# A change to a kernel

A Trainium2 kernel in raw Bass. Each change is traced through the code before it is run; then its result is given, and at the end why.

## The inputs

From the reference program:

~~~python
D_MODEL = 1024
BATCH = 1
SEQ = 1024
DEPTH = 1
D_MIX = D_MODEL
SSM_WIDTH = D_MIX // 2
SSM_GROUP = 16
SSM_GROUPS = SSM_WIDTH // SSM_GROUP
SSM_STATE = 64
MLA_HEADS = 4
QK_NOPE = 128
QK_ROPE = 64
QK_DIM = QK_NOPE + QK_ROPE
V_HEAD = 128
MLA_WIDTH = MLA_HEADS * V_HEAD
Q_LORA = 256
KV_LORA = 128
PLE_DIM = 256
ROPE_THETA = 10000.0
Q_BLOCK = 128
LN_EPS = 1e-5
RMS_EPS = 1e-6
DT_MIN = 1e-3
DT_MAX = 1e-1
MAX_POS_OFFSET = 4096
DEEPNORM_ALPHA = (2 * DEPTH) ** 0.25
DEEPNORM_BETA = (8 * DEPTH) ** -0.25
IN_SPLITS = (SSM_WIDTH, SSM_WIDTH, Q_LORA, KV_LORA, QK_ROPE, MLA_WIDTH)
D_IN = sum(IN_SPLITS)
IN_SPLIT_POINTS = tuple(int(v) for v in np.cumsum(IN_SPLITS)[:-1])
GRID_W = 64
HEAD_DIM = 64
N_HEADS_DIL = 8
N_HEADS_NA = 8
WIDTH_DIL = N_HEADS_DIL * HEAD_DIM
WIDTH_NA = N_HEADS_NA * HEAD_DIM
DIL_PATTERNS = ((128, 1), (512, 4), (2048, 16))
QUERY_BLOCK = 64
NA_ROWS_MAX = 8
NA_COLS = 16
T5_BUCKETS = 32
T5_MAX_DISTANCE = 1024
D_FF = 2816
CONV_WIDTH = 3
def setup_inputs(seed=0):
    out = dict(first_inputs(seed))
    for name, value in second_inputs(seed + 1).items():
        if name != "x":
            out[name + "_2"] = value
    return out
def setup_inputs(seed=0):
    import zlib
    import numpy as np
    out = dict(_drawn_inputs(seed))
    spreads = {}
    factors = {'a_re': 64.0,
     'a_im': 64.0,
     'log_dt': 64.0,
     'b_re': 64.0,
     'b_im': 64.0,
     'c_re': 64.0,
     'c_im': 64.0,
     'b_glu': 8.0,
     'q_norm_g': 8.0,
     'kv_norm_g': 8.0,
     'g_mix_2': 8.0,
     'g_ffn_2': 3.758,
     'conv_b_2': 8.0,
     'g_final_2': 2.704}
    for name, (base, spread) in spreads.items():
        noise = np.random.default_rng([zlib.crc32(name.encode()), seed]).standard_normal(out[name].shape)
        drawn = base * np.exp(spread * noise) if base else spread * noise
        out[name] = __import__('jax').numpy.asarray(drawn.astype(out[name].dtype))
    for name, factor in factors.items():
        out[name] = (out[name] * factor).astype(out[name].dtype)
    return out
~~~

## The kernel

This version passes the check below. Parts that the changes do not touch are left out, as marked.

~~~python
import math
from contextlib import ExitStack
import numpy as np
import concourse.bass as bass
from concourse import mybir
F32 = mybir.dt.float32
I32 = mybir.dt.int32
F32R = mybir.dt.float32r
ALU = mybir.AluOpType
ACT = mybir.ActivationFunctionType
P = 128
SEQ = 1024
D = 1024
FT = D // P
BANK = 512
# ... lines 16 to 23 left out
STEP = P // GC
# ... lines 25 to 27 left out
HEADS2, HD = 8, 64
N_UP = 22
# ... lines 30 to 43 left out
def program(nc, t, out):
    with ExitStack() as ctx:
        sems = {}
        def S(name):
            if name not in sems:
                sems[name] = ctx.enter_context(nc.semaphore(name))
            return sems[name]
# ... lines 51 to 60 left out
        ps = ctx.enter_context(nc.psum_tensor("ps", [P, 8, BANK], F32))
        def sb(name, cols, dt=F32):
            return ctx.enter_context(nc.sbuf_tensor(f"sb_{name}", [P, cols], dt))
        def page(a, n=1, off=0):
            return cols(a * PAGE + off, (a + n) * PAGE + off)
        def pages(a, n):
            return page(a, n).rearrange("p (k t) -> p k t", k=n)
# ... lines 68 to 71 left out
        ones = sb("ones", P)
        rope_c = sb("rope_c", 2)
        eps = sb("eps", 2)
        csilu = sb("csilu", 8)
        ada = sb("ada", 48)
# ... lines 77 to 82 left out
        ada_raw = sb("ada_raw", 48)
        pick = sb("pick", P)
        def V(name, k):
            a, _ = VEC[name]
            return vec[:, a + k:a + k + 1]
        def VV(name):
            a, n = VEC[name]
            return vec[:, a:a + n]
# ... lines 91 to 119 left out
        X2, X2_SUM = pages(42, FT), page(15)
# ... lines 121 to 127 left out
        DQ, DK, DVT = pages(28, 4), pages(24, 4), pages(38, 4)
        DV = cols(12 * PAGE, 12 * PAGE + 19 * BANK).rearrange("p (s d) -> p s d", s=19)
        DTAB = [32 * PAGE, 12 * PAGE + 19 * BANK]
        DSC = [page(35), page(37), page(38)]
        DPT, DPC = 39 * PAGE, 40 * PAGE
        QN2, ONT = pages(12, 4), pages(16, 4)
# ... lines 134 to 137 left out
        NB = cols(38 * PAGE, 41 * PAGE).rearrange("p (b i v r c) -> p b i v r c", b=2, i=2, v=2, r=16)
        COLM = cols(41 * PAGE, 41 * PAGE + 24)
        VTR = pages(16, 4)
        MRG, GT = pages(20, FT), pages(38, 2)
# ... lines 142 to 148 stand in the diff
        WR_1 = rounded_pages("w_parts_1", 36, 4)
        MH, ML = rounded_pages("mix_high", (15, 46, 48, 49, 42, 43, 44, 45), 8), \
            rounded_pages("mix_low", (16, 17, 18, 19, 24, 25, 26, 27), 8)
# ... lines 152 to 156 left out
        x_spill = nc.dram_tensor("residual", (D, SEQ), F32, kind="Internal").ap()\
            .rearrange("(k p) t -> p k t", p=P)
        relb, gains, zero = sb("relb", 8), sb("gains", 16), sb("zero", 1)
# ... lines 160 to 231 left out
        def attention_dve(dve, A, bufs, items, per_turn, turns, scale, before):
            SBUF, PTB = bufs
            n, step, used = len(items), 0, 0
            for what in steps_of(items, per_turn, turns):
# ... lines 236 to 238 left out
                if isinstance(what, str):
                    _, dst, times = turns[int(what)]
# ... lines 241 to 248 left out
                if i < n:
                    bias, w = items[i][1:3]
# ... lines 251 to 277 left out
        def attention_act(act, A, bufs, items, scale):
            SBUF, PTB = bufs
            n = len(items)
            for i in range(n + LAG):
                if i < n:
# ... lines 283 to 286 left out
                    act.activation(SBUF[i % NSB][:, 0:w], SBUF[i % NSB][:, 0:w], ACT.Exp,
                                   bias=stat[:, 4 + i % 4:5 + i % 4], scale=scale,
# ... lines 289 to 325 left out
        def dl_turned(u, i):
            near = DPT + 512 * (u % 2) + 256 * i
            return two_ranges(near, DPC + 512 * (u % 4) + 256 * i - near)
        def dl_pe(pe):
            for u in range(DL_UNITS + DL_OUT):
                if u < DL_UNITS:
                    hp, b = divmod(u, 8)
                    first = dl_window(b)[0]
# ... lines 334 to 383 left out
        def dl_dve(dve):
            for u in range(DL_UNITS + DL_OUT):
                if u < DL_UNITS:
# ... lines 387 to 392 left out
                    for i in range(2):
                        k = 2 * (u % 4) + i
                        near = dl_window(b)[2]
# ... lines 396 to 410 left out
        def dl_act(act):
            for u in range(DL_UNITS + DL_OUT):
# ... lines 413 to 427 left out
                if o >= 0 and o % 4 == 3:
                    hp, half = divmod(o // 4, 2)
# ... lines 430 to 443 left out
        def na_unit(u):
            hp, m = divmod(u, 8)
            first = max(m - 1, 0)
# ... lines 447 to 515 left out
        def na_act(act):
            for u in range(NA_UNITS + OUT_LAG):
# ... lines 518 to 537 left out
                if o >= 0 and o % 4 == 3:
                    hp, half = divmod(o // 4, 2)
# ... lines 540 to 563 left out
        def tiles_to(N, k):
            names = list(NORMS)
            return sum(NORMS[x] for x in names[:names.index(N)]) + k
        def norms_to(N):
            return list(NORMS).index(N) + 1
        def centred_to(N, k):
            return (FT if N == "ln_1" else 0) + k
        def quarters(x):
            return x.rearrange("p (j t) -> p j t", j=4)
        SPREAD = ps[:, 4:8, 0:256]
        def sum_tiles(pe, bank, ones_, x, start, stop):
            for j in range(4):
                mm = pe.matmul(ps[32 * j:32 * j + 32, bank, 0:256], ones_[:, 0:32], x[:, 256 * j:256 * j + 256],
                               start=start, stop=stop)
            return mm
# ... lines 579 to 582 left out
            return mm
        def norm_pe(pe, N, kts, src, ones_, centered, T, ready=None, parts=FT):
            if centered:
                for k in range(parts):
# ... lines 587 to 593 stand in the diff
                sum_tiles(pe, 2, ones_, T[k % 2], k == 0, k == kts - 1).then_inc(S("norm_square_used"), 1)
# ... lines 595 to 604 stand in the diff
            if k == 0:
                return
            dve.wait_ge(S("norm_square"), tiles_to(N, k + 1))
            if k >= 2:
# ... lines 609 to 655 stand in the diff
        BLOCKS_WIN = 32
        B_UKV, B_UQ, B_GLU, B_PP = 32, 33, 35, 37
        B_WOUT = 39
# ... lines 659 to 665 left out
        B_UP = B_WOUT2 + 8
        B_DOWN = B_UP + 2 * N_UP
# ... lines 668 to 670 left out
        def nth(b):
            return KINDS[:b - B_WOUT].count(KINDS[b - B_WOUT])
        @block.sync
        def _(sp):
            def load(b, q, src, cols=PAGE):
                sp.dma_start(ring[:, b % RING, 0:cols], src).then_inc(S(f"w_landed{b % RING}"), 16)
            def loads(base, first, srcs):
                for j, (src, cols) in enumerate(srcs):
                    if not (isinstance(first, int) and first + j < RING):
                        sp.wait_ge(S("w_used"), first + (j - RING + 1))
# ... lines 681 to 738 left out
            for hp in range(4):
                if hp >= 2:
                    sp.wait_ge(S("na_scores_read"), 16 * (hp - 1))
                for i in range(2):
                    for r in range(16):
                        first = min(max(r - 4, 0), 8)
                        src = bass.AP(t["rpb"].tensor, (15 * (2 * hp + i) + r - first) * P + 48, [[1, 8], [P, 8], [1, 24]])
# ... lines 746 to 755 left out
                sp.wait_ge(S("norm_ready"), tiles_to("final", k + 1))
# ... lines 757 to 805 left out
            pool.wait_ge(S("norm_ready"), tiles_to("q_norm", 2))
# ... lines 807 to 874 left out
        def _(act):
# ... lines 876 to 897 left out
            def z(tile, dst, func):
                act.wait_ge(S("z_tile"), tile + 1)
                src = two(2 * (tile % 2))
                if tile < 4:
                    dst = dst.rearrange("p (s n) -> p n s", s=STEP)
                    src = src.rearrange("p (n s) -> p n s", s=STEP)
                act.activation(dst, src, func).then_inc(S("z_free"), 1)
            def ada_read(a0, n):
# ... lines 906 to 955 left out
            for m in range(4):
                act.wait_ge(S("q_tile"), m + 1)
                act.activation(QN[:, m, :], two(2 * (m % 2)), ACT.Copy).then_inc(S("q_free"), 1)
# ... lines 959 to 969 left out
            for m in range(8):
                act.wait_ge(S("pp_tile"), m + 1)
                act.activation(PP[:, m, :], two(2 * (m % 2)), ACT.Copy).then_inc(S("pp_free"), 1)
                if m % 2:
                    act.activation(MH[4 + m // 2], GM[:, m // 2, :], ACT.Copy).then_inc(S("gm_high"), 1)
            for m in range(8):
                act.wait_ge(S("u_ready"), m + 1)
                act.activation(UH[m], XN[:, m, :], ACT.Copy).then_inc(S("u_high"), 1)
            ada_read(16, 8)
            for m in range(8):
# ... lines 980 to 1009 stand in the diff
                    src = two(2 * (m % 2))
                    if m < 4 and A == "na":
                        act.activation(QN2[:, m, :].rearrange("p (m r c) -> p m r c", m=8, c=8), by_tile(src),
                                       ACT.Copy, scale=HD ** -0.5).then_inc(S("na_qk_free"), 1)
                    elif m < 4:
                        act.activation(DQ[:, m, :].rearrange("p (b r j) -> p b r j", b=8, r=4),
                                       src.rearrange("p (b j r) -> p b r j", b=8, r=4),
                                       ACT.Copy, scale=HD ** -0.5).then_inc(S("dil_qk_free"), 1)
                    else:
                        keys = K2 if A == "na" else DK
                        act.activation(keys[:, m - 4, :], src, ACT.Copy).then_inc(S(f"{A}_qk_free"), 1)
                ada_read(a0, 8)
# ... lines 1022 to 1027 stand in the diff
                act.wait_ge(S("na_v_tiles"), j + 1)
                act.activation(VTR[:, j, :].rearrange("p (m r c) -> p m r c", m=8, c=8), by_tile(two(2 * j)), ACT.Copy)\
                    .then_inc(S("na_v_act"), 1)
            qk_tiles("na", 40)
            na_act(act)
            act.wait_ge(S("na_out_read"), 8)
            for k in range(FT):
                act.activation(BH[k], OAT[:, k, :] if k < 4 else ONT[:, k - 4, :], ACT.Copy).then_inc(S("h_high"), 1)
            def merge_body(i):
                for j in range(4):
                    for half in range(2):
                        act.wait_ge(S("gate_tile"), i * 8 + (2 * j + half + 1))
                        if not (isinstance(i, int) and i == 0 and j < 1):
                            act.wait_ge(S("gate_used"), i * 4 + j)
                        act.activation(GT[:, half, :], two(2 * half), ACT.Sigmoid)\
# ... lines 1043 to 1047 left out
            act.dma_start(X3, x_spill).then_inc(S("x2_back"), 16)
            for k in range(FT):
                high(k, "gate_used", k + 1, MRG)
            act.wait_ge(S("gains_made"), 2)
            for k in range(FT):
# ... lines 1053 to 1061 stand in the diff
                        act.wait_ge(S("up_tile"), i * 4 + (2 * j + half + 1))
                        if not (isinstance(i, int) and i == 0):
                            act.wait_ge(S("ffn_ready"), i * 2 + (j - 1))
                        n = i * 2 + j
                        act.activation(UPB[:, 2 * j + half, :], two(4 * j + 2 * half), ACT.Identity,
                                       scale=one(conv, n + (2 + half) * N_UP),
                                       bias=one(conv, n + (6 + half) * N_UP)).then_inc(S("up_centre"), 1)
# ... lines 1069 to 1074 left out
            act.wait_ge(S("up_tile"), 2 * N_UP)
            act.dma_start(X4, x_spill).then_inc(S("x3_back"), 16)
            act.wait_ge(S("ffn_ready"), N_UP)
            for kk in range(2 * N_UP):
                if N_UP + 3 <= kk < N_UP + 7:
                    act.wait_ge(S("x4_ready"), kk - N_UP - 2)
                    square_act(act, "final", kk - N_UP - 3, lambda k: X4[:, k, :], TEMPS_4)
                if kk >= 2:
                    act.wait_ge(S("down_used"), kk - 1)
                act.activation(AR[kk % 2], ACTV[:, kk % N_UP, :], ACT.Copy).then_inc(S("ffn_high"), 1)
# ... lines 1085 to 1092 stand in the diff
            def link(ins):
                chain[0] += 1
                ins.then_inc(S("dve_chain"), 1)
                dve.wait_ge(S("dve_chain"), chain[0])
            def tt(o, a, b, op):
                link(dve.tensor_tensor(o, a, b, op))
            def reduce_angle(a, n):
                link(dve.tensor_scalar(n, a, 1.0 / _TWO_PI, ROUND, ALU.mult, ALU.add))
                link(dve.tensor_scalar(n, n, ROUND, None, ALU.subtract))
                for part in (TP1, TP2, TP3):
                    link(dve.scalar_tensor_tensor(a, n, -part, a, ALU.mult, ALU.add))
                link(dve.tensor_scalar(a, a, PI_IN, -PI_IN, ALU.min, ALU.max))
# ... lines 1105 to 1260 left out
            dve.wait_ge(S("norm_ready"), tiles_to("q_norm", 2))
# ... lines 1262 to 1279 left out
            for m in range(4):
# ... lines 1281 to 1285 left out
                dve.sem_inc(S("glu_used"), 1)
            dve.wait_ge(S("cm_landed"), 16)
            attention_dve(dve, "mla", BUFS_1, *mla_items(), MLA_SCALE, lambda i: None)
            for k in range(4):
                dve.wait_ge(S("gm_high"), k + 1)
                dve.tensor_tensor(ML[4 + k], GM[:, k, :], MH[4 + k].bitcast(F32), ALU.subtract).then_inc(S("gm_split"), 1)
            for m in range(8):
                dve.wait_ge(S("wo_tile"), m + 1)
                dve.scalar_tensor_tensor(XN[:, m, :], XN[:, m, :], ALPHA, two(2 * (m % 2)),
                                         ALU.mult, ALU.add).then_inc(S("u_ready"), 1)
            for k in range(8):
                dve.wait_ge(S("u_high"), k + 1)
                dve.tensor_tensor(UL[k], XN[:, k, :], UH[k].bitcast(F32), ALU.subtract).then_inc(S("u_split"), 1)
            for i in range(2):
                for j in range(4):
                    m = 4 * i + j
                    dve.wait_ge(S("pg_free"), m + 1)
                    tt(X2[:, m, :], X2[:, m, :], PP[:, m, :], ALU.mult)
                    dve.tensor_tensor(X2[:, m, :], XN[:, m, :], X2[:, m, :], ALU.add)\
                        .then_inc(S("ple_ready"), 1)
                    dve.wait_ge(S("ple_ready"), m + 1)
                    if m:
                        if m > 1:
# ... lines 1309 to 1328 stand in the diff
            for s in range(19):
                dve.wait_ge(S("dil_v_turned"), s + 1)
                dve.tensor_copy(DV[:, s, :], ps[:, 5 + s % 3, :]).then_inc(S("dil_v_ready"), 1)
# ... lines 1332 to 1340 left out
            dve.wait_ge(S("ada_read"), 5)
            tt(ada[:, 32:48], ada_raw[:, 32:48], VV("b_ada")[:, 32:48], ALU.add)
            link(dve.scalar_tensor_tensor(gains[:, 8:16], ada[:, 32:40], 1.0, VV("g_ffn"), ALU.add, ALU.mult))
            dve.sem_inc(S("gains_made"), 1)
            for k in range(FT):
                dve.wait_ge(S("h_high"), FT + k + 1)
                dve.tensor_tensor(BL[k], OAT[:, k, :] if k < 4 else ONT[:, k - 4, :], BH[k].bitcast(F32),
                                  ALU.subtract).then_inc(S("h_split"), 1)
            def merge_body(i):
                for j in range(4):
# ... lines 1351 to 1356 left out
                    dve.tensor_tensor(pg(MRG, i * 4 + j), a, b, ALU.add).then_inc(S("gate_used"), 1)
# ... lines 1358 to 1360 left out
            low(2 * FT, lambda k: MRG[:, k, :])
            dve.wait_ge(S("x2_back"), 16)
            for m in range(FT):
# ... lines 1364 to 1373 stand in the diff
                    n = i * 2 + j
                    for half in range(2):
                        y, src = UPB[:, 2 * j + half, :], two(4 * j + 2 * half)
                        dve.wait_ge(S("up_centre"), i * 4 + (2 * j + half + 1))
                        dve.scalar_tensor_tensor(y[:, 1:], src[:, :SEQ - 1],
                                                 one(conv, n + (half * N_UP)), y[:, 1:],
                                                 ALU.mult, ALU.add).then_inc(S("up_left"), 1)
                        dve.wait_ge(S("up_left"), i * 4 + (2 * j + half + 1))
                        dve.scalar_tensor_tensor(y[:, :SEQ - 1], src[:, 1:],
                                                 one(conv, n + ((4 + half) * N_UP)), y[:, :SEQ - 1],
                                                 ALU.mult, ALU.add).then_inc(S("up_taps"), 1)
# ... lines 1385 to 1388 left out
            for kk in range(2 * N_UP + 1):
                if kk in (N_UP + 1, 2 * N_UP):
# ... lines 1391 to 1393 left out
                    for j in range(4):
                        x = X4[:, 4 * g + j, :]
                        dve.scalar_tensor_tensor(x, two(2 * j), ada[:, 40 + 4 * g + j:41 + 4 * g + j], x,
                                                 ALU.mult, ALU.add).then_inc(S("x4_ready"), 1)
                if N_UP + 4 <= kk < N_UP + 8:
                    square_dve(dve, "final", kk - N_UP - 4, TEMPS_4)
                if kk < 2 * N_UP:
# ... lines 1401 to 1409 stand in the diff
                pe.wait_ge(S(f"w_landed{b % RING}"), 16 * (b // RING + 1) if q is None else q * 16 + 16)
            def tile(bank, slot, rhs, kts=FT, at=0, start=True, stop=True, k0=0, step=P, give_back=False, ready=None,
                     between=None):
                for k in range(kts):
                    if ready:
                        ready(k)
                    if between and k == kts // 2:
                        between()
                    for nt in range(2):
                        mm = pe.matmul(ps[:, bank + nt, :], ring[:, slot, at + k * step:at + k * step + P],
                                       rhs(k0 + k)[:, nt * BANK:(nt + 1) * BANK],
                                       start=start and k == 0, stop=stop and k == kts - 1)
                        if give_back and k == 0 and nt == 0:
                            mm.then_inc(S("w_used"), 1)
                return mm
            def ada_column(a, back):
                pe.wait_ge(S("ada_summed"), a + 1)
                a0, n = [x for x in ADA_STAGES if x[0] <= a][-1]
                if a == a0 and a > 0:
                    pe.wait_ge(S("ada_read"), ADA_STAGES.index((a0, n)))
# ... lines 1430 to 1439 left out
            def products(bank, w_high, w_low, high, low, give_back=None, ready=None, low_ready=None, between=None):
                late = low_ready is not None
# ... lines 1442 to 1460 left out
            def tile3(bank, slot, give_back=None, waits=None, between=None):
                ready = None if waits is None else lambda k: pe.wait_ge(S("h_split"), waits + k + 1)
                return products(bank, WR[slot], WR[2 + slot], HH, HL, give_back, ready, None, between)
            def with_ada(tiles, base, a0, done, free, rhs, ready=None):
                for m in range(*tiles):
# ... lines 1466 to 1469 left out
                    tile(2 * (m % 2), b % RING, rhs, ready=ready if m == 0 else None, give_back=m > 0,
                         between=(lambda: ada_column(a0 + m - 1, "w_used")) if m else None).then_inc(S(done), 1)
# ... lines 1472 to 1477 left out
                     lambda k: pe.wait_ge(S("norm_ready"), tiles_to("ln_emb", k + 1)))
# ... lines 1479 to 1529 left out
            pe.wait_ge(S("norm_scaled"), tiles_to("kv_norm", 1))
            norm_pe(pe, "q_norm", 2, None, ones_q[:], False, TEMPS_2)
            pe.wait_ge(S("norm_ready"), tiles_to("kv_norm", 1))
# ... lines 1533 to 1546 left out
            pe.sem_inc(S("w_used"), 1)
            pe.wait_ge(S("norm_ready"), tiles_to("q_norm", 2))
# ... lines 1549 to 1556 left out
            pe.sem_inc(S("w_used"), 1)
# ... lines 1558 to 1566 left out
            pe.sem_inc(S("w_used"), 1)
# ... lines 1568 to 1578 left out
                    pe.sem_inc(S("w_used"), 1)
# ... lines 1580 to 1584 left out
            for m in range(8):
# ... lines 1586 to 1591 left out
                if m % 4 == 3:
                    pe.wait_ge(S("pp_tile"), m + 1)
                    pe.sem_inc(S("w_used"), 1)
            def mixed(k):
                pe.wait_ge(S("gs_split" if k < 4 else "gm_split"), k % 4 + 1)
            def split_with_ada(base, a0, done, free, before, high, low, ready, low_ready=None):
                for m in range(8):
                    n = nth(base + 2 * m)
                    pe.wait_ge(S("w_split"), n + 1)
# ... lines 1601 to 1604 left out
                    products(2 * (m % 2), WR_1[n % 2], WR_1[2 + n % 2], high, low, "w_used" if m else None,
                             None if m else ready, None if m else low_ready,
                             (lambda: ada_column(a0 + m - 1, "raw_used")) if m else None).then_inc(S(done), 1)
                ada_last(a0 + 7, "raw_used", "w_used")
            split_with_ada(B_WOUT, 16, "wo_tile", "u_ready", "pp_free", MH, ML, mixed)
            split_with_ada(B_WPG, 24, "pg_tile", "pg_free", "u_ready", UH, UL, lambda k: pe.wait_ge(S("u_high"), k + 1),
                           lambda k: pe.wait_ge(S("u_split"), k + 1))
# ... lines 1612 to 1626 stand in the diff
                else:
                    bank = 5 + s % 3
                    if s < 8:
                        src = lambda j: DVT[:, j, :].rearrange("p (i x r) -> p r i x", i=2, r=4)[:, s // 2, s % 2, :]
                    else:
                        first = P * (s - 7) - 64 if s < 15 else (0, 1, 6, 7)[s - 15] * P
                        src = lambda j: DVT[:, j, first:first + P]
                for j in range(4):
                    mm = pe.transpose(ps[:, bank, j * P:(j + 1) * P], src(j), ident[:])
                mm.then_inc(S(f"{A}_v_turned"), 1)
            def qk_tiles(A, base, a0):
                sets, banks = (8, 2) if A == "na" else (19, 3)
                for m in range(8):
                    n = nth(base + 2 * m)
                    pe.wait_ge(S("w_split"), n + 1)
# ... lines 1642 to 1645 left out
                    tile3(2 * (m % 2), n % 2, "w_used" if m else None,
                          between=(lambda: ada_column(a0 + m - 1, "raw_used")) if m else None)\
# ... lines 1648 to 1676 left out
                pe.sem_inc(S("w_used"), 1)
# ... lines 1678 to 1691 left out
            for m in range(8):
# ... lines 1693 to 1697 left out
                    tile3(2 * half, n % 2, "w_used" if m or half else None).then_inc(S("gate_tile"), 1)
# ... lines 1699 to 1702 left out
                for k in range(FT):
                    if m == 0:
                        pe.wait_ge(S("h_split"), FT + k + 1)
                    for q, (w_, x_) in enumerate(((0, BH), (0, BL), (2, BH))):
                        for nt in range(2):
# ... lines 1708 to 1710 left out
                            if k == 0 and q == 0 and nt == 0:
                                mm.then_inc(S("w_used"), 1)
                mm.then_inc(S("branch_tile"), 1)
            pe.wait_ge(S("branch_tile"), 8)
            pe.sem_inc(S("w_used"), 1)
            pe.wait_ge(S("gate_free"), 16)
            pe.wait_ge(S("gate_used"), 8)
            def wo2_body(i):
                first = isinstance(i, int) and i == 0
                for j in range(4):
                    n = nth(B_WOUT2 + j)
                    pe.wait_ge(S("w_split"), i * 4 + (n + 1))
                    if not (first and j < 2):
                        pe.wait_ge(S("x3_ready"), i * 4 + (j - 1))
                    start = first and j == 0
                    tile3(2 * (j % 2), n % 2, None if start else "w_used", 2 * FT if start else None)\
                        .then_inc(S("wo2_tile"), 1)
            wo2_body(0)
            with pe.Fori(1, 2) as i:
                wo2_body(i)
# ... lines 1731 to 1748 stand in the diff
            pe.wait_ge(S("up_tile"), 2 * N_UP)
            pe.sem_inc(S("w_used"), 1)
            pe.wait_ge(S("ffn_ready"), N_UP)
            for kk in range(2 * N_UP):
                g, k = divmod(kk, N_UP)
                n = nth(B_DOWN + kk // 2)
                pe.wait_ge(S("w_split"), n + 1)
                pe.wait_ge(S("ffn_split"), kk + 1)
                for m in range(4):
                    if k == 0 and g == 1:
                        pe.wait_ge(S("x4_ready"), m + 1)
# ... lines 1760 to 1767 left out
def kernel(**inputs):
# ... lines 1769 to 1826 left out
    onehot = _np.zeros((33, 2048), _np.float32)
    onehot[bucket, _np.arange(2048)] = 1.0
    onehot[32] = _np.where(times > 0, _np.log(_np.maximum(times, 1)), MASKED)
# ... lines 1830 to 1857 left out
~~~

## The check

Each version is built for the chip and then run in the instruction-level simulator with its race detector on. The run must end, and the outputs must be finite and agree with the reference within bounds. A version can fail by a data race, a semaphore race, a deadlock, NaN or inf, wrong values, a read of memory that it has not written, or a refusal by the build. The simulator fills memory that was never written with NaN and refuses most reads of bytes that still belong to an earlier tile.

## Change 1, to the kernel above

~~~diff
--- before.py
+++ after.py
@@ -142,7 +142,7 @@
         ACTV, UPB = pages(12, N_UP), pages(38, 4)
         TEMPS_4 = (page(42), page(43), page(44))
         TEMPS_5 = (page(28), page(29), page(30))
-        HV, HV2 = pages(24, FT), pages(20, FT)
+        HV, HV2, H4 = pages(24, FT), pages(20, FT), pages(16, 4)
         X3, X4 = pages(12, FT), pages(4, FT)
         HH, HL = rounded_pages("h_high", 4, FT), rounded_pages("h_low", 42, FT)
         WR = rounded_pages("w_parts", 34, 4)
@@ -587,7 +587,7 @@
                     ready(k)
                     mm = sum_tiles(pe, 0, ones_, src(k), k == 0, k == parts - 1)
                 mm.then_inc(S("norm_mean"), 1)
-                pe.wait_ge(S("norm_mean_read"), centred_to(N, FT) // FT)
+                pe.wait_ge(S("norm_stat_read"), centred_to(N, FT) // FT)
                 spread_tiles(pe, T[2][:, 0:256]).then_inc(S("norm_mean_spread"), 1)
             for k in range(kts):
                 pe.wait_ge(S("norm_square"), tiles_to(N, k + 1))
@@ -595,10 +595,15 @@
             pe.wait_ge(S("norm_rstd"), norms_to(N))
             spread_tiles(pe, T[2][:, 256:512]).then_inc(S("norm_spread"), 1)
         SUMMED = ("rms_ffn", "final")
+        ADDED = {"rms_ffn": 7, "final": 4}
         def added_to(N, k):
-            return (FT - 1) * (1 + SUMMED.index(N)) + max(k, 1)
+            return FT - 1 + (ADDED["rms_ffn"] - 1) * SUMMED.index(N) + max(k, 1)
+        def summed_to(N, k):
+            return tiles_to("rms_ffn", 0) + SUMMED.index(N) + k - ADDED[N] + 1
         def square_act(act, N, k, src, T):
-            if k >= 2:
+            if k - 2 >= ADDED[N]:
+                act.wait_ge(S("norm_square_used"), summed_to(N, k - 2))
+            elif k >= 2:
                 act.wait_ge(S("tile_added"), added_to(N, k - 2))
             act.activation(T[k % 2], src(k), ACT.Square).then_inc(S("norm_square"), 1)
         def square_dve(dve, N, k, T):
@@ -609,47 +614,55 @@
                 dve.wait_ge(S("tile_added"), added_to(N, k - 1))
             dve.tensor_tensor(T[2], T[0] if k == 1 else T[2], T[k % 2], ALU.add).then_inc(S("tile_added"), 1)
         def sum_pe(pe, N, T):
-            pe.wait_ge(S("tile_added"), added_to(N, FT - 1))
-            sum_tiles(pe, 2, ones[:], T[2], True, True).then_inc(S("norm_square_used"), 1)
+            pe.wait_ge(S("tile_added"), added_to(N, ADDED[N] - 1))
+            sum_tiles(pe, 2, ones[:], T[2], True, False)
+            for k in range(ADDED[N], FT):
+                pe.wait_ge(S("norm_square"), tiles_to(N, k + 1))
+                sum_tiles(pe, 2, ones[:], T[k % 2], False, k == FT - 1).then_inc(S("norm_square_used"), 1)
             pe.wait_ge(S("norm_rstd"), norms_to(N))
             spread_tiles(pe, T[2][:, 256:512]).then_inc(S("norm_spread"), 1)
-        def norm_act(act, N, kts, src, dst, gain, bias, epscol, centered, T, then=None):
-            if N in SUMMED:
-                act.wait_ge(S("norm_square_used"), tiles_to(SUMMED[0], SUMMED.index(N) + 1))
-            else:
-                for k in range(kts):
-                    if centered:
-                        act.wait_ge(S("norm_centred"), centred_to(N, k + 1))
-                    if k >= 2:
-                        act.wait_ge(S("norm_square_used"), tiles_to(N, k - 1))
-                    act.activation(T[k % 2], src(k), ACT.Square).then_inc(S("norm_square"), 1)
-                act.wait_ge(S("norm_square_used"), tiles_to(N, kts))
+        def root_act(act, N, T, epscol):
+            act.wait_ge(S("norm_square_used"), summed_to(N, FT - 1))
             act.activation(T[2][:, 256:512], ps[:, 2, 0:256], ACT.Sqrt, bias=eps[:, epscol:epscol + 1])\
                 .then_inc(S("norm_std"), 1)
+        def squares_act(act, N, kts, src, epscol, centered, T):
+            for k in range(kts):
+                if centered:
+                    act.wait_ge(S("norm_centred"), centred_to(N, k + 1))
+                if k >= 2:
+                    act.wait_ge(S("norm_square_used"), tiles_to(N, k - 1))
+                act.activation(T[k % 2], src(k), ACT.Square).then_inc(S("norm_square"), 1)
+            act.wait_ge(S("norm_square_used"), tiles_to(N, kts))
+            act.activation(T[2][:, 256:512], ps[:, 2, 0:256], ACT.Sqrt, bias=eps[:, epscol:epscol + 1])\
+                .then_inc(S("norm_std"), 1)
+        def norm_act(act, N, kts, src, dst, gain, bias, epscol, centered, T):
+            squares_act(act, N, kts, src, epscol, centered, T)
             for k in range(kts):
                 act.wait_ge(S("norm_scaled"), tiles_to(N, k + 1))
-                if then and k > 0:
-                    then(k - 1)
                 if bias is None:
                     act.activation(dst(k), dst(k), ACT.Copy, scale=gain(k)).then_inc(S("norm_ready"), 1)
                 else:
                     act.activation(dst(k), dst(k), ACT.Identity, scale=gain(k), bias=bias(k))\
                         .then_inc(S("norm_ready"), 1)
-            if then:
-                then(kts - 1)
         def norm_dve(dve, N, kts, src, dst, centered, T):
+            rstd_dve(dve, N, kts, src, centered, T)
+            for k in range(kts):
+                dve.tensor_tensor(quarters(dst(k)), quarters(src(k)), SPREAD, ALU.mult).then_inc(S("norm_scaled"), 1)
+        def rstd_dve(dve, N, kts, src, centered, T, between=None):
             if centered:
                 dve.wait_ge(S("norm_mean"), centred_to(N, FT) // FT)
-                dve.tensor_copy(T[2][:, 0:256], ps[:, 0, 0:256]).then_inc(S("norm_mean_read"), 1)
+                dve.tensor_copy(T[2][:, 0:256], ps[:, 0, 0:256]).then_inc(S("norm_stat_read"), 1)
                 dve.wait_ge(S("norm_mean_spread"), centred_to(N, FT) // FT)
                 for k in range(kts):
                     dve.tensor_tensor(quarters(src(k)), quarters(src(k)), SPREAD, ALU.subtract)\
                         .then_inc(S("norm_centred"), 1)
+            if between:
+                between()
             dve.wait_ge(S("norm_std"), norms_to(N))
             dve.reciprocal(T[2][:, 256:512], T[2][:, 256:512]).then_inc(S("norm_rstd"), 1)
             dve.wait_ge(S("norm_spread"), norms_to(N))
-            for k in range(kts):
-                dve.tensor_tensor(quarters(dst(k)), quarters(src(k)), SPREAD, ALU.mult).then_inc(S("norm_scaled"), 1)
+        def y_ready(k):
+            return tiles_to("ln_1", 0) + max(2 * k, 1)
         TEMPS_1 = (page(24), page(25), page(26))
         TEMPS_2 = (page(44), page(45), page(46))
         TEMPS_3 = (page(12), page(13), page(14))
@@ -980,30 +993,40 @@
                 act.wait_ge(S("pg_tile"), m + 1)
                 act.activation(X2[:, m, :], two(2 * (m % 2)), ACT.Sigmoid).then_inc(S("pg_free"), 1)
             ada_read(24, 8)
-            norm_act(act, "ln_1", FT, lambda k: X2[:, k, :], lambda k: X2[:, k, :],
-                     lambda k: V("ln_g", k), lambda k: V("ln_b", k), 0, True, TEMPS_3)
+            squares_act(act, "ln_1", FT, lambda k: X2[:, k, :], 0, True, TEMPS_3)
             def high(k, ready, count, src):
                 act.wait_ge(S(ready), count)
                 act.activation(HH[k], src[:, k, :], ACT.Copy).then_inc(S("h_high"), 1)
-            act.wait_ge(S("gains_made"), 1)
-            act.wait_ge(S("norm_ready"), tiles_to("ln_1", FT))
-            act.dma_start(x_spill, X2).then_inc(S("x2_spilled"), 16)
-            norm_act(act, "rms_mix", FT, lambda k: X2[:, k, :], lambda k: HV[:, k, :],
-                     lambda k: gains[:, k:k + 1], lambda k: ada[:, k:k + 1], 1, False, TEMPS_3,
-                     lambda k: high(k, "norm_ready", tiles_to("rms_mix", k + 1), HV))
             act.wait_ge(S("pool_step"), POOL_STEP["dist_masked"])
             act.wait_ge(S("dist_tile"), 1)
-            far = ps[0:HEADS2, 4:8, :].rearrange("p b (x f) -> p b x f", f=4)[:, :, :, 3]
-            near = page(22)[0:HEADS2, 0:512]
-            every4 = page(22)[0:HEADS2, 512:1024]
-            act.activation(near[:, 191:256], ps[0:HEADS2, 5, 447:512], ACT.Copy).then_inc(S("dist_free"), 1)
-            act.activation(near[:, 256:320], ps[0:HEADS2, 6, 0:64], ACT.Copy).then_inc(S("dist_free"), 1)
-            act.activation(every4.rearrange("p (b x) -> p b x", b=4)[:, 0], far[:, 0], ACT.Copy).then_inc(S("dist_free"), 1)
-            act.activation(every4[:, 128:239], far[:, 1, 0:111], ACT.Copy).then_inc(S("dist_free"), 1)
-            act.activation(every4[:, 272:384], far[:, 2, 16:128], ACT.Copy).then_inc(S("dist_free"), 1)
-            act.activation(every4[:, 384:512], far[:, 3], ACT.Copy).then_inc(S("dist_free"), 1)
-            act.wait_ge(S("dist_free"), 6)
+            near, every4 = page(22)[0:HEADS2, 0:512], page(22)[0:HEADS2, 512:1024]
+            act.activation(near[:, 191:320], ps[0:HEADS2, 1, 0:129], ACT.Copy).then_inc(S("dist_free"), 1)
+            act.activation(every4[:, 0:239], ps[0:HEADS2, 3, 0:239], ACT.Copy).then_inc(S("dist_free"), 1)
+            act.activation(every4[:, 272:512], ps[0:HEADS2, 3, 272:512], ACT.Copy).then_inc(S("dist_free"), 1)
+            act.wait_ge(S("dist_free"), 3)
             act.dma_start(dist_dram, page(22)[0:HEADS2, :]).then_inc(S("dist_in_dram"), 16)
+            for k in range(FT):
+                act.wait_ge(S("norm_scaled"), tiles_to("ln_1", k + 1))
+                if k >= 2:
+                    act.wait_ge(S("norm_square_used"), tiles_to("rms_mix", k - 1))
+                act.activation(TEMPS_3[k % 2], X2[:, k, :], ACT.Square, bias=V("ln_b", k)).then_inc(S("norm_square"), 1)
+            def biased(k):
+                act.activation(HV[:, k, :], X2[:, k, :], ACT.Identity, bias=V("ln_b", k)).then_inc(S("norm_ready"), 1)
+            biased(0)
+            act.wait_ge(S("norm_square_used"), tiles_to("rms_mix", FT))
+            act.activation(TEMPS_3[2][:, 256:512], ps[:, 2, 0:256], ACT.Sqrt, bias=eps[:, 1:2]).then_inc(S("norm_std"), 1)
+            act.wait_ge(S("gains_made"), 1)
+            for k in range(FT):
+                if k + 1 < FT:
+                    biased(k + 1)
+                act.wait_ge(S("norm_scaled"), tiles_to("rms_mix", k + 1))
+                act.activation(HH[k], X2[:, k, :], ACT.Identity, scale=gains[:, k:k + 1], bias=ada[:, k:k + 1])\
+                    .then_inc(S("norm_ready"), 1)
+                if k >= 4:
+                    act.wait_ge(S("h_split"), k - 3)
+                act.activation(H4[:, k % 4, :], X2[:, k, :], ACT.Identity, scale=gains[:, k:k + 1], bias=ada[:, k:k + 1])\
+                    .then_inc(S("h_high"), 1)
+            act.dma_start(x_spill, HV).then_inc(S("x2_spilled"), 16)
             def qk_tiles(A, a0):
                 for m in range(8):
                     act.wait_ge(S(f"{A}_qk_tile"), m + 1)
@@ -1022,6 +1045,7 @@
             for j in range(2):
                 act.wait_ge(S("dil_v_tiles"), j + 1)
                 act.activation(DVT[:, j, :], two(2 * j), ACT.Copy).then_inc(S("dil_v_act"), 1)
+            act.wait_ge(S("x2_spilled"), 16)
             qk_tiles("dil", 32)
             dl_act(act)
             for j in range(2):
@@ -1053,9 +1077,14 @@
                 act.wait_ge(S("x3_ready"), k + 1)
                 square_act(act, "rms_ffn", k, lambda k: X3[:, k, :], TEMPS_5)
             act.dma_start(x_spill, X3).then_inc(S("x3_spilled"), 16)
-            norm_act(act, "rms_ffn", FT, lambda k: X3[:, k, :], lambda k: HV2[:, k, :],
-                     lambda k: gains[:, 8 + k:9 + k], lambda k: ada[:, 24 + k:25 + k], 1, False, TEMPS_5,
-                     lambda k: high(k, "norm_ready", tiles_to("rms_ffn", k + 1), HV2))
+            root_act(act, "rms_ffn", TEMPS_5, 1)
+            for k in range(FT):
+                act.wait_ge(S("norm_scaled"), tiles_to("rms_ffn", k + 1))
+                act.activation(HH[k], HV2[:, k, :], ACT.Identity, scale=gains[:, 8 + k:9 + k], bias=ada[:, 24 + k:25 + k])\
+                    .then_inc(S("h_high"), 1)
+            for k in range(FT):
+                act.activation(HV2[:, k, :], HV2[:, k, :], ACT.Identity, scale=gains[:, 8 + k:9 + k],
+                               bias=ada[:, 24 + k:25 + k]).then_inc(S("norm_ready"), 1)
             def up_body(i):
                 for j in range(2):
                     for half in range(2):
@@ -1085,8 +1114,7 @@
             for k in range(4, FT):
                 act.wait_ge(S("x4_ready"), k + 1)
                 square_act(act, "final", k, lambda k: X4[:, k, :], TEMPS_4)
-            norm_act(act, "final", FT, lambda k: X4[:, k, :], lambda k: X4[:, k, :],
-                     lambda k: V("g_final", k), None, 1, False, TEMPS_4)
+            root_act(act, "final", TEMPS_4, 1)
         @block.vector
         def _(dve):
             chain = [0]
@@ -1309,20 +1337,34 @@
                             dve.wait_ge(S("tile_added"), m - 1)
                         dve.tensor_tensor(X2_SUM, X2_SUM if m > 1 else X2[:, 0, :], X2[:, m, :], ALU.add)\
                             .then_inc(S("tile_added"), 1)
-            norm_dve(dve, "ln_1", FT, lambda k: X2[:, k, :], lambda k: X2[:, k, :], True, TEMPS_3)
-            dve.wait_ge(S("ada_read"), 3)
-            tt(ada[:, 0:32], ada_raw[:, 0:32], VV("b_ada")[:, 0:32], ALU.add)
-            link(dve.scalar_tensor_tensor(gains[:, 0:8], ada[:, 8:16], 1.0, VV("g_mix"), ALU.add, ALU.mult))
-            dve.sem_inc(S("gains_made"), 1)
-            norm_dve(dve, "rms_mix", FT, lambda k: X2[:, k, :], lambda k: HV[:, k, :], False, TEMPS_3)
-            def low(base, src):
+            def modulation_1():
+                dve.wait_ge(S("ada_read"), 3)
+                tt(ada[:, 0:32], ada_raw[:, 0:32], VV("b_ada")[:, 0:32], ALU.add)
+                link(dve.scalar_tensor_tensor(gains[:, 0:8], ada[:, 8:16], 1.0, VV("g_mix"), ALU.add, ALU.mult))
+                dve.sem_inc(S("gains_made"), 1)
+            rstd_dve(dve, "ln_1", FT, lambda k: X2[:, k, :], True, TEMPS_3, modulation_1)
+            for k in range(FT):
+                x = quarters(X2[:, k, :])
+                dve.scalar_tensor_tensor(x, x, V("ln_g", k), SPREAD, ALU.mult, ALU.mult).then_inc(S("norm_scaled"), 1)
+            rstd_dve(dve, "rms_mix", FT, None, False, TEMPS_3)
+            dve.tensor_copy(quarters(page(15)), SPREAD).then_inc(S("norm_stat_read"), 1)
+            dve.wait_ge(S("norm_stat_read"), 3)
+            def low_mix(k):
+                dve.wait_ge(S("h_high"), k + 1)
+                dve.tensor_tensor(HL[k], H4[:, k % 4, :], HH[k].bitcast(F32), ALU.subtract).then_inc(S("h_split"), 1)
+            for k in range(FT):
+                dve.wait_ge(S("norm_ready"), y_ready(k))
+                dve.tensor_tensor(X2[:, k, :], HV[:, k, :], page(15), ALU.mult).then_inc(S("norm_scaled"), 1)
+                if k:
+                    low_mix(k - 1)
+            low_mix(FT - 1)
+            def low(base, src, ready=None):
                 for k in range(FT):
+                    if ready:
+                        ready(k)
                     dve.wait_ge(S("h_high"), base + k + 1)
                     dve.tensor_tensor(HL[k], src(k), HH[k].bitcast(F32), ALU.subtract)\
                         .then_inc(S("h_split"), 1)
-            dve.wait_ge(S("x2_spilled"), 16)
-            dve.wait_ge(S("norm_scaled"), tiles_to("rms_mix", FT))
-            low(0, lambda k: HV[:, k, :])
             for j in range(2, 4):
                 dve.wait_ge(S("dil_v_tiles"), j + 1)
                 dve.tensor_copy(DVT[:, j, :], two(2 * j)).then_inc(S("dil_v_dve"), 1)
@@ -1364,10 +1406,11 @@
                 dve.wait_ge(S("wo2_tile"), m + 1)
                 dve.scalar_tensor_tensor(X3[:, m, :], two(2 * (m % 2)), ada[:, 16 + m:17 + m], X3[:, m, :],
                                          ALU.mult, ALU.add).then_inc(S("x3_ready"), 1)
-                square_dve(dve, "rms_ffn", m, TEMPS_5)
+                if m < ADDED["rms_ffn"]:
+                    square_dve(dve, "rms_ffn", m, TEMPS_5)
             dve.wait_ge(S("x3_ready"), 8)
             norm_dve(dve, "rms_ffn", FT, lambda k: X3[:, k, :], lambda k: HV2[:, k, :], False, TEMPS_5)
-            low(3 * FT, lambda k: HV2[:, k, :])
+            low(3 * FT, lambda k: HV2[:, k, :], lambda k: dve.wait_ge(S("norm_ready"), tiles_to("rms_ffn", k + 1)))
             dve.wait_ge(S("x3_spilled"), 16)
             with dve.Fori(0, N_UP // 2) as i:
                 for j in range(2):
@@ -1401,9 +1444,10 @@
                     dve.wait_ge(S("ffn_high"), kk + 1)
                     dve.tensor_tensor(AR[2 + kk % 2], ACTV[:, kk % N_UP, :],
                                       AR[kk % 2].bitcast(F32), ALU.subtract).then_inc(S("ffn_split"), 1)
-            for k in range(4, FT):
-                square_dve(dve, "final", k, TEMPS_4)
-            norm_dve(dve, "final", FT, lambda k: X4[:, k, :], lambda k: X4[:, k, :], False, TEMPS_4)
+            rstd_dve(dve, "final", FT, None, False, TEMPS_4)
+            for k in range(FT):
+                x = quarters(X4[:, k, :])
+                dve.scalar_tensor_tensor(x, x, V("g_final", k), SPREAD, ALU.mult, ALU.mult).then_inc(S("norm_ready"), 1)
         @block.tensor
         def _(pe):
             def block_landed(b, q=None):
@@ -1612,15 +1656,15 @@
             pe.wait_ge(S("ada_read"), 3)
             norm_pe(pe, "ln_1", FT, lambda k: X2_SUM, ones[:], True, TEMPS_3,
                     lambda k: pe.wait_ge(S("tile_added"), FT - 1), 1)
-            norm_pe(pe, "rms_mix", FT, None, ones[:], False, TEMPS_3)
-            pe.wait_ge(S("norm_scaled"), tiles_to("rms_mix", FT))
             pe.wait_ge(S("relb_landed"), 16)
             pe.wait_ge(S("onehot_landed"), 16)
-            for x in range(4):
-                mm = pe.matmul(ps[0:HEADS2, 4 + x, :], relb[0:33, :], page(20, 2)[0:33, x * BANK:(x + 1) * BANK],
-                               start=True, stop=True)
-            mm.then_inc(S("dist_tile"), 1)
-            pe.wait_ge(S("dist_free"), 6)
+            onehot = page(20, 2)[0:33, :]
+            pe.matmul(ps[0:HEADS2, 1, 0:129], relb[0:33, :], onehot[:, 959:1088], start=True, stop=True)
+            pe.matmul(ps[0:HEADS2, 3, :], relb[0:33, :], onehot.rearrange("p (x f) -> p f x", f=4)[:, 3, :],
+                      start=True, stop=True).then_inc(S("dist_tile"), 1)
+            norm_pe(pe, "rms_mix", FT, None, ones[:], False, TEMPS_3)
+            pe.wait_ge(S("dist_free"), 3)
+            pe.wait_ge(S("norm_stat_read"), 3)
             def values_turned(A, s):
                 if A == "na":
                     src, bank = lambda j: VTR[:, j, s * P:(s + 1) * P], 5 + s % 2
@@ -1731,18 +1775,34 @@
             pe.wait_ge(S("wo2_tile"), 8)
             pe.sem_inc(S("w_used"), 1)
             sum_pe(pe, "rms_ffn", TEMPS_5)
-            pe.wait_ge(S("norm_scaled"), tiles_to("rms_ffn", FT))
+            def up_first():
+                for late in (False, True):
+                    for m in range(2):
+                        n = nth(B_UP + m)
+                        pe.wait_ge(S("w_split"), n + 1)
+                        for k in range(FT):
+                            pe.wait_ge(S("h_split" if late else "h_high"), 3 * FT + k + 1)
+                            for w_ in (0,) if late else (0, 2):
+                                for nt in range(2):
+                                    mm = pe.matmul(ps[:, 2 * m + nt, :], WR[n % 2 + w_][:, k * P:(k + 1) * P],
+                                                   (HL if late else HH)[k][:, nt * BANK:(nt + 1) * BANK],
+                                                   start=not late and k == 0 and w_ == 0, stop=late and k == FT - 1)
+                                    if late and m and k == 0 and nt == 0:
+                                        mm.then_inc(S("w_used"), 1)
+                        if late:
+                            mm.then_inc(S("up_tile"), 1)
+                pe.wait_ge(S("norm_scaled"), tiles_to("rms_ffn", FT))
             def up_body(i):
                 first = isinstance(i, int) and i == 0
-                for j in range(2):
+                if first:
+                    up_first()
+                for j in range(1 if first else 0, 2):
                     for half in range(2):
                         n = nth(B_UP + 2 * j + half)
                         pe.wait_ge(S("w_split"), i * 4 + (n + 1))
                         if not first:
                             pe.wait_ge(S("up_taps"), i * 4 + (2 * j + half - 3))
-                        start = first and j == 0 and half == 0
-                        tile3(4 * j + 2 * half, n % 2, None if start else "w_used", 3 * FT if start else None)\
-                            .then_inc(S("up_tile"), 1)
+                        tile3(4 * j + 2 * half, n % 2, "w_used").then_inc(S("up_tile"), 1)
             up_body(0)
             with pe.Fori(1, N_UP // 2) as i:
                 up_body(i)
~~~

### Trace

1. The diff in order.
- `H4` is new: pages 16–19.
- `norm_mean_read` is renamed `norm_stat_read`.
- `ADDED = {"rms_ffn": 7, "final": 4}`: DVE adds only the first squares and PE adds the rest into bank 2. `added_to`, `summed_to`, `square_act` and `sum_pe` change with it.
- `norm_act` and `norm_dve` are split into `squares_act`, `root_act` and `rstd_dve`; `y_ready` is new.
- ACT, ln_1/rms_mix: dist copies from banks 1 and 3, squares with bias, `biased(k)` into HV, HH and H4 written directly, spill from HV.
- ACT, rms_ffn: HH first, then HV2 in place. ACT, final: root only.
- DVE: `modulation_1`, stt by `SPREAD`, copy to `page(15)`, `low_mix`, `low` with a wait, the square cut at `m < 7`, final stt.
- PE: dist matmuls in banks 1 and 3, and `up_first` with two open groups in banks 0–3.

2. `norm_stat_read` counts. ln_emb gives 1, ln_1 gives 2 (`centred_to(N, FT) // FT`), and the copy `dve.tensor_copy(quarters(page(15)), SPREAD)` gives 3. All three increments are on DVE, and the waits for 3 on DVE and PE match. Page 15 was X2_SUM; PE's mean read of it precedes `norm_mean`, which DVE waited on. Closed.

3. Does `y_ready` count correctly? ACT increments `norm_ready` in this order: biased(0) 1, biased(1) 2, HH[0] 3, biased(2) 4, HH[1] 5, and so on. biased(k) is therefore number max(2k, 1), which is the formula. For k = 7 it is 14, and the last HH makes 16. Closed.

4. Is there a cycle between ACT and DVE? ACT trip k issues biased(k+1), then waits for rms_mix scale k+1. DVE trip k needs only biased(k). At ACT k = 4, `h_split` ≥ 1 comes from low_mix(0), issued in DVE trip 1. At k = 7 it needs 4, which is low_mix(3), issued in DVE trip 4. Neither side waits on the future.

5. HL starts at page 42, as X2 does. low_mix(k-1) writes HL[k-1] over X2[k-1]. ACT's two reads of that page precede `h_high` = k, on which low_mix waits. H4 slot k % 4 is rewritten only after `h_split` k-3. Closed.

6. The spill `act.dma_start(x_spill, HV)` reads pages 24–31. ACT has waited for norm_scaled of every k, and each of those followed a DVE wait on the matching biased(k). DK and DQ overwrite these pages after `act.wait_ge(S("x2_spilled"), 16)`. Closed.

7. Dist: bank 1 gets 129 columns of `onehot[:, 959:1088]`, so column 0 is old bank 5, offset 447, matching the former slices (447–511, then bank 6, 0–64). Bank 3 takes every fourth column from 3, 512 in all. PE uses bank 2 for rms_mix, which is a different bank. Three `dist_free` increments meet the waits for 3. Closed.

8. rms_mix square: ACT computes (X2 + ln_b)², where X2 is already scaled by ln_g, and the same bias builds HV. T[0] and T[1] are free because `squares_act` ended with `norm_square_used` at tiles_to("ln_1", FT). Closed.

9. rms_ffn sums. `tile_added` stands at 7 after X2_SUM. DVE runs `square_dve` for m = 0..6; m = 0 returns, and m = 1..6 bring it to 13. PE waits `added_to("rms_ffn", 6)` = 7 + 0 + 6 = 13. That count agrees, as does `summed_to("rms_ffn", 7)`, base + 1 for the single later square.

10. What does 13 say about bank 2? PE's second `wo2_body`, i = 1, j = 3, is tile 7: `tile3(2 * (j % 2), ...)` starts at bank 2, and writes banks 2 and 3. DVE consumes it at m = 7 by `dve.scalar_tensor_tensor(X3[:, m, :], two(2 * (m % 2)), ...)`, giving `x3_ready` = 8. The definition of `two` is left out, but this operand is the tile PE has put at bank 2.

11. DVE order: at m = 6, stt, then square_dve(6), which raises `tile_added` to 13. Only then at m = 7 does it wait for `wo2_tile` 8 and read banks 2 and 3. So 13 precedes that read.
PE order after tile 7: `pe.wait_ge(S("wo2_tile"), 8)`, `pe.sem_inc(S("w_used"), 1)`, then `pe.wait_ge(S("tile_added"), added_to(N, ADDED[N] - 1))` and `sum_tiles(pe, 2, ones[:], T[2], True, False)`. That writes `ps[32j:32j+32, 2, 0:256]` in all four quadrants with start set.

12. Does another wait hold PE until DVE has read tile 7? `wo2_body` waits `x3_ready` at i * 4 + (j - 1), so at most 4 + 2 = 6, which covers tile 5. `wo2_tile` is PE's own. The `norm_square` wait, which does imply `x3_ready` 8 through ACT, stands after the first `sum_tiles`, in front of the k = 7 sum only. In the old code `added_to(N, FT - 1)` needed square 7, so it implied the read was over; the cut to 7 removed that cover. Nothing orders the PE write of bank 2 with the DVE read. Both can be released by `wo2_tile` = 8. The Trainium skill's PSUM page says TensorE writing and VectorE reading one bank and quadrant at once raises a collision, and asks for a semaphore guard by bank. This is an unguarded access, with overwritten values as a further possible result.

13. The final norm has the same shape: `added_to("final", 3)` = 7 + 6 + 3 = 16 is reached in the first half of the down loop, before DVE reads x4 tiles 4..7 at kk = 2 * N_UP. Any wait before its `sum_pe` would lie in left-out lines, so nothing is decided there.

14. `up_first`: the m = 0 group is in banks 0–1 and m = 1 in banks 2–3, so the interleaved groups do not share a bank. SPREAD is in banks 4–7, and the j = 1 tiles come after `norm_scaled`. `h_high` reaches 24 + k + 1 from ACT with no dependency on PE. HV2 is rewritten on ACT before `norm_ready`, on which `low` waits. No cycle appears.

15. Weighing: the ln_1/rms_mix rework closes on counts and ordering. The first fault met is in rms_ffn, where PE starts the sum in bank 2 on `tile_added` 13 while DVE's read of wo2 tile 7 from bank 2 is unordered with it. The missing order is present on every schedule, so the race detector should report it before any value comparison. The forecast is a data race on PSUM bank 2.

Verdict before the run: it fails with a data race (chance of passing: 5 in 100).

### Result

The version failed with a data race.

~~~text
PsumBankConflict: PSUM bank conflict (core 0): PE WRITE(ps) and the earlier DVE READ(ps) both use PSUM bank 2, partitions 0-31, and nothing orders them: the earlier instruction is DVE instruction #1062 and engine PE is only synchronized with DVE instructions through #1061.
Prior Instruction I-5426 : DVE TensorScalarPtr wait:S[wo2_tile]>=8 out=[dt.float32@back_set+7168:[[38912, 128], [1, 1024]]] in=[dt.float32@ps_set+1024:[[4096, 128], [1, 1024]], dt.float32@sb_ada_set+23:[[48, 128], [1, 1]], dt.float32@back_set+7168:[[38912, 128], [1, 1024]]] op0=AluOpType.mult reverse0=False op1=AluOpType.add reverse1=False apply_transpose=False is_tensor_scalar_addr=False is_scalar_tensor_tensor=True is_tensor_tensor_scan=False negate_second_output=False  update:S[x3_ready]++1
Current Instruction I-12858 :  PE Matmult wait:S[tile_added]>=13 out=[dt.float32@ps_set+1024:[[4096, 32], [1, 256]]] in=[dt.float32@back_set+18432:[[38912, 128], [1, 256]], dt.float32@sb_ones_set:[[128, 128], [1, 32]]] start_tensor_calc=True stop_tensor_calc=False tile_size=(128, 32) tile_position=(0, 0) 
~~~

## Trying a fix

Step 12 found this: PE I-12858, released by `tile_added` 13, writes bank 2 unordered with DVE #1062 (I-5426), which raises `x3_ready` to 8. PE needs that count before its first sum. Step 13's "final" case likely shares the slip; `x4_ready` 8 closes it.

~~~diff
--- before.py
+++ after.py
@@ -616,4 +616,5 @@
         def sum_pe(pe, N, T):
             pe.wait_ge(S("tile_added"), added_to(N, ADDED[N] - 1))
+            pe.wait_ge(S("x3_ready" if N == "rms_ffn" else "x4_ready"), FT)
             sum_tiles(pe, 2, ones[:], T[2], True, False)
             for k in range(ADDED[N], FT):
~~~

Each count of 8 is raised by DVE's last read of the output tiles, so it orders every such read before the bank 2 write. Neither read depends on the sum that follows, so no cycle should appear, provided the left-out final call stands after the down tiles. The remaining risk is a fault further on, in `up_first` or the final norm, which the first message hid. The printed counts there agree. Chance of passing: 86 in 100.

The patched version passed the check.

The run confirms that `x3_ready` 8 orders DVE's last bank 2 read before PE's first sum; it was not run on a chip. This cures the fault, giving up only the start of that sum before tile 7 is read. For "final", whose call stands in left-out lines, no run tested the wait alone; count 8 asks more than bank 2 needs, since DVE's j = 1 read already raises `x4_ready` to 6.

## Why change 1 failed

The rule comes from the message and from the Trainium skill's PSUM page: TensorE writing and VectorE reading one bank and quadrant at once collide, with an error and mostly wrong data. Before the change, `added_to(N, FT - 1)` asked for 14, a count raised only after the m = 7 read. On a chip, harm comes when the two accesses overlap, and also when PE's write lands before DVE has read tile 7 (not run).

The trace in hindsight. The forecast was right; steps 10 to 12 decided it.

Step 4, "DVE trip k needs only biased(k)": for k >= 1 it also runs `low_mix(k - 1)`, which waits `h_high` >= k; still no cycle.

Step 7, "bank 6, 0–64": the slice `0:64` ends at 63, and 65 + 64 = 129.

Step 13, "first half of the down loop": `square_dve` 3 runs at kk = N_UP + 7 = 29, past N_UP = 22, so in the second half. The step left the final norm undecided because of left-out lines; the patched version adds a wait there, which does not show that one was missing.

Step 14, "no dependency on PE": ACT waits `norm_scaled`, which needs PE's `norm_spread`, issued earlier, so the conclusion stands.

To carry over. When a change lowers the count that PE waits for before it reuses a PSUM bank, find the last access to that bank by another engine and check that the new count, or another wait of PE before the reuse, still comes after it.
